# A change to a kernel

A Trainium2 kernel in Tile for eight cores. Each change is traced through the code before it is run; then its result is given, and at the end why.

## The inputs

From the reference program:

~~~python
D_MODEL = 1024
BATCH = 1
SEQ = 512
DEPTH = 2
CHUNK = 64
N_A_LAYERS = DEPTH // 2
N_B_LAYERS = DEPTH - N_A_LAYERS
EPS = 1e-6
MA_HEADS = 8
MA_QK = 64
MA_V = D_MODEL // MA_HEADS
MA_CONV = 4
MA_QK_COLS = 2 * MA_HEADS * MA_QK
MA_PROJ = MA_QK_COLS + 2 * D_MODEL + 2 * MA_HEADS
SB_HEADS = 16
SB_DIM = D_MODEL // SB_HEADS
SB_BLOCK = 128
PEER_HEADS = 8
PEER_NKEYS = 128
PEER_EXPERTS = PEER_NKEYS * PEER_NKEYS
PEER_QDIM = 256
PEER_TOPK = 16
PEER_BLOCK = 128
kernel_name = 'hybrid_mlstm_stickbreaking_peer'
_drawn_inputs = setup_float32
def setup_float32(seed: int = 0) -> dict:
    key = jax.random.key(0)
    ks = jax.random.split(key, 24)
    f32 = jnp.float32
    d = D_MODEL
    def nrm(k, shape, scale):
        return jax.random.normal(k, shape, f32) * scale
    def gain(k, shape):
        return 1.0 + 0.02 * jax.random.normal(k, shape, f32)
    if_base = jnp.concatenate([jnp.zeros((MA_HEADS,), f32), jnp.linspace(3.0, 6.0, MA_HEADS, dtype=f32)])
    return {
        'x': nrm(ks[0], (BATCH, SEQ, d), 1.0),
        'c': nrm(ks[1], (BATCH, d), 1.0),
        'ada_w': nrm(ks[2], (DEPTH, d, 6 * d), 0.5 * d ** -0.5),
        'ada_b': nrm(ks[3], (DEPTH, 6 * d), 0.01),
        'norm_mix_g': gain(ks[4], (DEPTH, d)),
        'norm_ffn_g': gain(ks[5], (DEPTH, d)),
        'ma_w_in': nrm(ks[6], (N_A_LAYERS, d, MA_PROJ), d ** -0.5),
        'ma_conv_w': nrm(ks[7], (N_A_LAYERS, MA_CONV, MA_QK_COLS), MA_CONV ** -0.5),
        'ma_b_if': if_base + nrm(ks[8], (N_A_LAYERS, 2 * MA_HEADS), 0.1),
        'ma_hnorm_g': gain(ks[9], (N_A_LAYERS, MA_HEADS, MA_V)),
        'ma_w_out': nrm(ks[10], (N_A_LAYERS, d, d), d ** -0.5),
        'kv_ada_w': nrm(ks[11], (d, 2 * d), 0.5 * d ** -0.5),
        'kv_ada_b': nrm(ks[12], (2 * d,), 0.01),
        'kv_norm_g': gain(ks[13], (d,)),
        'kv_w': nrm(ks[14], (d, 2 * d), d ** -0.5),
        'k_norm_g': gain(ks[15], (SB_DIM,)),
        'sb_w_q': nrm(ks[16], (N_B_LAYERS, d, d), d ** -0.5),
        'sb_q_norm_g': gain(ks[17], (N_B_LAYERS, SB_DIM)),
        'sb_w_out': nrm(ks[18], (N_B_LAYERS, d, d), d ** -0.5),
        'peer_w_q': nrm(ks[19], (DEPTH, d, PEER_HEADS * PEER_QDIM), d ** -0.5),
        'peer_sub_keys': nrm(ks[20], (DEPTH, 2, PEER_NKEYS, PEER_QDIM // 2), (PEER_QDIM // 2) ** -0.5),
        'peer_u': nrm(ks[21], (DEPTH, PEER_EXPERTS, d), d ** -0.5),
        'peer_v': nrm(ks[22], (DEPTH, PEER_EXPERTS, d), PEER_HEADS ** -0.5),
    }
def setup_float32(seed=0):
    import zlib
    import numpy as np
    out = dict(_drawn_inputs(seed))
    spreads = {}
    factors = {'ada_b': 3.67,
     'norm_mix_g': 7.136,
     'norm_ffn_g': 4.581,
     'ma_hnorm_g': 8.0,
     'kv_ada_b': 8.0,
     'kv_norm_g': 8.0,
     'k_norm_g': 8.0,
     'sb_q_norm_g': 8.0}
    for name, (base, spread) in spreads.items():
        noise = np.random.default_rng([zlib.crc32(name.encode()), seed]).standard_normal(out[name].shape)
        drawn = base * np.exp(spread * noise) if base else spread * noise
        out[name] = __import__('jax').numpy.asarray(drawn.astype(out[name].dtype))
    for name, factor in factors.items():
        out[name] = (out[name] * factor).astype(out[name].dtype)
    return out
def setup_inputs():
    return {k: jnp.asarray(v).astype(jnp.bfloat16) for k, v in setup_float32(0).items()}
~~~

## The kernel

This version passes the check below. Parts that the changes do not touch are left out, as marked.

~~~python
from concourse import mybir, bass
from concourse.kernels.custom_comms.mesh import (
    tile_mesh_allgather_device,
    tile_mesh_alltoall_device,
    tile_mesh_reducescatter_device,
)
DEBUG = False
RG = [list(range(8))]
BF = mybir.dt.bfloat16
F16 = mybir.dt.float16
F32 = mybir.dt.float32
I32 = mybir.dt.int32
ALU = mybir.AluOpType
ACT = mybir.ActivationFunctionType
AX = mybir.AxisListType
EPS = 1e-6
LNEXP = "natural_log_exp_and_others"
GELU = "gelu_and_others"
E8 = ("core_a", "core_b", "hbm")
def input_shard_spec():
    return {
        "kv_ada_w": (None, E8),
        "kv_ada_b": (E8,),
        "ma_hnorm_g": (None, E8, None),
        "sb_w_q": (None, None, E8),
        "peer_u": (None, E8, None),
        "peer_v": (None, E8, None),
    }
def kernel(tc, ins, outs):
    nc = tc.nc
    pid = nc.partition_id()
    V, S, T, P = nc.vector, nc.scalar, nc.tensor, nc.gpsimd
    ld = nc.sync.dma_start
    def dbg(name, ap):
        if DEBUG:
            d = nc.dram_tensor("dbg_" + name, list(ap.shape), ap.dtype)
            nc.sync.dma_start(out=d[tuple(slice(None) for _ in ap.shape)], in_=ap)
    from contextlib import ExitStack
    DI = mybir.DependencyInfo
    NOSYNC = DI(mybir.DependencyClass.NoSync, mybir.DependencyReason.DATA)
    SYNC = DI(mybir.DependencyClass.Sync, mybir.DependencyReason.DATA)
    tabs = {"pre": None, "cur": []}
    def use_set(name):
        p = S.preload_act_table_set(name)
        for i in tabs["cur"]:
            tc.add_manual_dep(p.ins, i.ins.name, NOSYNC, reason="table set order")
        if tabs["pre"] is not None:
            tc.add_manual_dep(p.ins, tabs["pre"].ins.name, NOSYNC, reason="table set order")
        tabs["pre"], tabs["cur"] = p, []
    def tact(*a, **k):
        i = S.activation(*a, **k)
        tc.add_manual_dep(i.ins, tabs["pre"].ins.name, NOSYNC, reason="table set order")
        tabs["cur"].append(i)
        return i
    def behind(i, j):
        tc.add_manual_dep(i.ins, j.ins.name, NOSYNC, reason="issue order")
        return i
    last, nxt = {}, {}
    chain = []
    def bulk(out, in_):
        i = ld(out=out, in_=in_)
        depth = nxt.get("depth", 4)
        if nxt.get("gate"):
            tc.add_manual_dep(i.ins, nxt["gate"].pop().ins.name, SYNC, reason="prefetch after the exchange")
        if len(chain) < depth:
            tc.add_manual_dep(i.ins, last["gs"].ins.name, SYNC, reason="prefetch after the all-gather")
        else:
            tc.add_manual_dep(i.ins, chain[-depth].ins.name, SYNC, reason="prefetch depth")
        chain.append(i)
        return i
    with ExitStack() as top:
# ... lines 72 to 77 left out
        def bank(name, tag, dt=F32, shape=(128, 512)):
            return (ps4 if tag == "mm" else ps).tile(list(shape), dt, name=name, tag=tag)
        stc = const.tile([8, 128], BF, name="stc")
        ld(out=stc[:], in_=ins["c"][0].rearrange("(k p) -> k p", p=128))
        st = const.tile([128, 128], BF, name="st")
        V.memset(st[:], 0.0)
        part_a, part_b, part_1 = bass.ds(pid * 256, 256), bass.ds(pid * 512 + 2048, 512), bass.ds(pid * 768, 768)
        aw = big.tile([128, 8, 1024], BF, name="aw", tag="wq0")
# ... lines 86 to 90 left out
        idf = const.tile([128, 128], F32, name="idf")
        P.memset(idf[:], 0.0)
        P.affine_select(out=idf[:], in_=idf[:], compare_op=ALU.not_equal, fill=1.0, base=0, pattern=[[-1, 128]], channel_multiplier=1)
        idb = const.tile([128, 128], BF, name="idb")
        V.tensor_copy(out=idb[:], in_=idf[:])
        idh = const.tile([128, 128], F16, name="idh")
        V.tensor_copy(out=idh[:], in_=idf[:])
# ... lines 98 to 101 left out
        bif = const.tile([1, 16], BF, name="bif")
        ldp(out=bif[:], in_=ins["ma_b_if"][:, :])
        warm = const.tile([128, 512], BF, name="warm")
        V.memset(warm[:], 0.5)
        def warm_up(n, after=None):
            for _ in range(n):
                pw = bank("pw", "u")
                m = T.matmul(pw[:], lhsT=warm[:, 0:128], rhs=warm[:], start=True, stop=True)
                if after is not None:
                    behind(m, after)
        warm_up(4)
        pair = const.tile([128, 128], F32, name="pair")
        onesf = const.tile([128, 128], F32, name="onesf")
        V.memset(onesf[:], 1.0)
        one_row = onesf[0:1, :]
        one16 = const.tile([1, 512], F16, name="one16")
        V.memset(one16[:], 1.0)
        epsc = const.tile([128, 1], F32, name="epsc")
        V.memset(epsc[:], EPS)
        cols = const.tile([128, 128], F32, name="cols")
        cols2 = const.tile([128, 128], F32, name="cols2")
        adaG = [const.tile([128, 48], F32, name="adaG0"), const.tile([128, 48], F32, name="adaG1")]
        adaK = const.tile([128, 16], F32, name="adaK")
        cs2 = const.tile([128, 8, 2], F16, name="cs2")
        a1k = const.tile([128, 8], F32, name="a1k")
        adaG1 = const.tile([128, 8, 8], F32, name="adaGx")
        kTs = const.tile([128, 2, 2, 128], BF, name="kTs")
        wout = big.tile([128, 8, 1024], BF, name="wout", tag="wout")
        uT = big.tile([128, 8, 2048], BF, name="uT", tag="uT")
        w1 = big.tile([128, 8, 384], BF, name="w1")
        wq1, wkv = w1[:, :, 0:128], w1[:, :, 128:384]
        ws1 = w1[:].bitcast(F16)
        x_own = res.tile([128, 512], F32, name="x_own")
        def u_load(L, t, es):
            for e in es:
                bulk(out=t[:, e, :], in_=ins["peer_u"][L][e * 128 : (e + 1) * 128, :])
        def src(un, e):
            if not isinstance(un, list):
                return un[:, e]
            return un[2][:, e - 11] if e >= 11 else un[e // 8][:, e % 8]
        def u_transpose(un, uT, es, after=None, eng=lambda e: V if e % 2 else S, cafter=None, vafter=None, tags=("u", "u")):
# ... lines 143 to 157 left out
        def ada_cols(wt, nb, bias, name, after=None):
            pa = bank("pa" + name, "u", F32, (128, nb, 2))
            for b in range(nb):
                for k in range(8):
                    m = T.matmul(pa[:, b, :], lhsT=wt[:, k, b * 128 : (b + 1) * 128], rhs=cs2[:, k, :], start=k == 0, stop=k == 7)
                    if after is not None:
                        behind(m, after)
            o = const.tile([128, nb], F32, name="ada_o" + name)
            V.tensor_add(out=o[:], in0=pa[:, :, 0], in1=bias[:, 0:nb])
            last["ada"] = V.tensor_add(out=o[:], in0=o[:], in1=pa[:, :, 1])
            last["pa"] = m
            return o
        def rstd_of(pool, ssq, n, name):
            r = pool.tile(list(ssq.shape), F32, name=name)
            np_ = ssq.shape[0]
            tact(r[:], ssq, ACT.Ln, bias=epsc[0:np_, :], scale=1.0 / n)
            tact(r[:], r[:], ACT.Exp, scale=-0.5)
            return r
        def fill_behind(n, i):
            pw = bank("pw", "t")
            for _ in range(n):
                last["fill"] = behind(T.matmul(pw[:], lhsT=warm[:, 0:128], rhs=warm[:], start=True, stop=True), i)
        mixer_engines = {mybir.EngineType.PE, mybir.EngineType.Activation, mybir.EngineType.DVE}
        def filler(n, tag="t"):
            pw = bank("pw", tag)
            for _ in range(n):
                T.matmul(pw[:], lhsT=warm[:, 0:128], rhs=warm[:], start=True, stop=True)
        def own_norm_T(pool, name, fill=0, mid=None):
            junk = pool.tile([128, 512], F32, name="junk" + name, tag="X0")
            ssq = pool.tile([128, 1], F32, name="ssq" + name, tag="ssq")
# ... lines 188 to 196 left out
            xn = pool.tile([128, 512], F32, name="xn" + name, tag="X1")
            V.tensor_scalar(xn[:], x_own[:], r[:], None, ALU.mult)
            pts = [bank("pT" + name, "mm", F32, (128, 2, 2, 64)) for _ in range(2)]
            for k in range(4):
# ... lines 201 to 204 left out
        def out_proj_residual(pool, yA, w, g, name, after=None):
            py = bank("py" + name, "mm")
            for k in range(8):
                for n in range(2):
                    last["py"] = T.matmul(py[64 * n : 64 * n + 64, :], lhsT=yA[:, k, :], rhs=w[:, k, n * 512 : (n + 1) * 512], start=k == 0, stop=k == 7)
                    if after is not None:
                        behind(last["py"], after)
            tmp = pool.tile([128, 512], F32, name="tmp" + name, tag="X3")
            V.tensor_mul(out=tmp[:], in0=py[:], in1=g[:])
            V.tensor_add(out=x_own[:], in0=x_own[:], in1=tmp[:])
        def v_load(L):
            t = bv.tile([128, 16, 1024], BF, name="vv", tag="vv")
            vs = ins["peer_v"][L].rearrange("(i j) d -> j i d", j=128)
            for i in range(16):
                bulk(out=t[:, i : i + 1, :], in_=vs[:, i : i + 1, :])
            return t
        A = [adaG[0][:], adaG[1][:]]
        rows_d = [nc.dram_tensor("gate_rows%d" % L, [2, 1024], F32) for L in range(2)]
        def gate_rows(L, dep=None, ld=ld):
            g1 = res.tile([128, 512], F32, name="g1_%d" % L, tag="g1")
            g2 = res.tile([128, 1024], F32, name="g2_%d" % L, tag="g2")
            ws = [ld(out=rows_d[L][i].rearrange("(k p) -> p k", p=128), in_=A[L][:, c : c + 8]) for i, c in enumerate((16, 40))]
            if dep is not None:
                for w in ws:
                    tc.add_manual_dep(w.ins, dep.ins.name, SYNC, reason="after the exchange")
            for n in range(2):
                r = ld(out=g1[64 * n : 64 * n + 64, :], in_=rows_d[L][0:1, n * 512 : (n + 1) * 512].to_broadcast([64, 512]))
                tc.add_manual_dep(r.ins, ws[0].ins.name, SYNC, reason="row written")
            r = ld(out=g2[:], in_=rows_d[L][1:2, :].to_broadcast([128, 1024]))
            tc.add_manual_dep(r.ins, ws[1].ins.name, SYNC, reason="row written")
            nxt["g1"], nxt["g2"] = g1, g2
        with tc.sbuf_pool(name="m0", bufs=1) as m0:
            xnat = m0.tile([128, 4, 1024], BF, name="xnat")
# ... lines 238 to 240 left out
            w4 = m0.tile([128, 8, 384], BF, name="w4")
            wg16 = m0.tile([128, 8, 16], BF, name="wg16")
            hng = m0.tile([128, 128], BF, name="hng")
            xob = m0.tile([128, 512], BF, name="xob")
            kn = m0.tile([128, 2, 2, 128], BF, name="kn")
            un0 = bv.tile([128, 16, 1024], BF, name="un0", tag="vv")
            pcc = bank("pcc", "u", BF, (128, 8))
            i_pcc = T.transpose(pcc[:], stc[:], idb[0:8, 0:8])
            ccol = m0.tile([128, 8], F32, name="ccol")
            V.tensor_copy(out=ccol[:], in_=pcc[:])
            sc = m0.tile([128, 8], F32, name="sc")
            i_sc = tact(sc[:], ccol[:], ACT.Exp, scale=-1.0)
            V.tensor_scalar(sc[:], sc[:], 1.0, None, ALU.add)
            V.reciprocal(sc[:], sc[:])
            V.tensor_mul(out=sc[:], in0=sc[:], in1=ccol[:])
# ... lines 256 to 259 left out
            abc = m0.tile([128, 12], F32, name="abc")
# ... lines 261 to 265 left out
            def later(i):
                tc.add_manual_dep(i.ins, last["ada"].ins.name, SYNC, reason="issue order")
                return i
# ... lines 269 to 283 left out
            st2 = const.tile([128, 128], BF, name="st2")
# ... lines 285 to 288 left out
            for h in range(2):
                ldp(out=st2[80:81, 64 * h : 64 * h + 64], in_=ins["sb_q_norm_g"][:, :])
                ldp(out=st2[81:82, 64 * h : 64 * h + 64], in_=ins["k_norm_g"][:].unsqueeze(0))
            headones = const.tile([128, 128], BF, name="headones")
            later(V.memset(headones[:], 0.0))
            for h in range(2):
                later(V.memset(headones[64 * h : 64 * h + 64, 64 * h : 64 * h + 64], 1.0))
            negones = const.tile([128, 128], F16, name="negones")
            later(V.memset(negones[:], -1.0))
            negtri = const.tile([128, 128], F16, name="negtri")
            later(P.affine_select(out=negtri[:], in_=negones[:], compare_op=ALU.is_gt, fill=0.0, base=0, pattern=[[-1, 128]], channel_multiplier=1))
            drop = const.tile([128, 128], F16, name="drop")
            later(P.memset(drop[:], 0.0))
            later(P.affine_select(out=drop[:], in_=drop[:], compare_op=ALU.is_gt, fill=-30000.0, base=0, pattern=[[1, 128]], channel_multiplier=-1))
            strict01 = const.tile([128, 128], F16, name="strict01")
            later(V.memset(strict01[:], 1.0))
            later(P.affine_select(out=strict01[:], in_=strict01[:], compare_op=ALU.is_gt, fill=0.0, base=0, pattern=[[1, 128]], channel_multiplier=-1))
            utri = const.tile([128, 128], F32, name="utri")
            later(P.affine_select(out=utri[:], in_=onesf[:], compare_op=ALU.is_ge, fill=0.0, base=0, pattern=[[1, 128]], channel_multiplier=-1))
            iota_i = const.tile([128, 128], I32, name="iota_i")
            later(P.iota(iota_i[:], pattern=[[1, 128]], base=0, channel_multiplier=0))
            rank_i = const.tile([128, 112], I32, name="rank_i")
            later(P.iota(rank_i[:, 0:64], pattern=[[1, 64]], base=0, channel_multiplier=0))
            later(P.iota(rank_i[:, 64:112].rearrange("p (a b) -> p a b", b=4), pattern=[[16, 12], [1, 4]], base=64, channel_multiplier=0))
            iota8 = const.tile([128, 128, 8], F16, name="iota8")
            later(P.tensor_copy(out=iota8[:], in_=iota_i[:].unsqueeze(2).to_broadcast([128, 128, 8])))
            nhalf = const.tile([128, 1], F32, name="nhalf")
            later(P.memset(nhalf[:], -0.5))
            pc = bank("pc", "t", BF, (128, 128))
            last["pa"] = behind(T.transpose(pc[:], st[:], idb[:]), last["pa"])
            behind(V.tensor_copy(out=cols[:], in_=pc[:]), last["ada"])
            xT = m0.tile([128, 8, 512], BF, name="xT")
            ssq = m0.tile([128, 4], F32, name="ssq0")
            for a in range(4):
                pt = bank("px", "mm", BF, (128, 8, 128))
                for k in range(8):
                    last["px"] = behind(T.transpose(pt[:, k, :], xnat[:, a, k * 128 : (k + 1) * 128], idb[:]), last["pa"])
                jk = m0.tile([128, 1024], BF, name="jk", tag="jk%d" % (a % 2))
                if a % 2:
                    behind(S.copy(out=xT[:, :, a * 128 : (a + 1) * 128], in_=pt[:]), i_sc)
                    behind(V.scalar_tensor_tensor(jk[:], xnat[:, a, :], 1.0, xnat[:, a, :], ALU.mult, ALU.mult, accum_out=ssq[:, a : a + 1]), last["ada"])
                else:
                    behind(V.tensor_copy(out=xT[:, :, a * 128 : (a + 1) * 128], in_=pt[:]), last["ada"])
                    behind(S.activation(jk[:], xnat[:, a, :], ACT.Square, accum_out=ssq[:, a : a + 1]), i_sc)
            rs0 = m0.tile([128, 4], F32, name="rs0")
            lnm = m0.tile([128, 4], F32, name="lnm")
            tact(lnm[:], ssq[:], ACT.Ln, bias=epsc[:], scale=1.0 / 1024.0)
            tact(rs0[:], lnm[:], ACT.Exp, scale=-0.5)
            wgf = m0.tile([128, 8, 2], F32, name="wgf")
            later(V.tensor_copy(out=wgf[:, :, 0:1], in_=wg16[:, :, bass.ds(pid, 1)]))
            later(V.tensor_copy(out=wgf[:, :, 1:2], in_=wg16[:, :, bass.ds(pid + 8, 1)]))
            gb = m0.tile([1, 2], F32, name="gbias")
            later(V.tensor_copy(out=gb[:, 0:1], in_=bif[:, bass.ds(pid, 1)]))
            later(V.tensor_copy(out=gb[:, 1:2], in_=bif[:, bass.ds(pid + 8, 1)]))
            lnc = m0.tile([128, 1], F32, name="lnc")
            V.memset(lnc[:], -2.772588722239781)
            qkp = m0.tile([128, 515], F32, name="qkp")
            v1 = m0.tile([128, 4, 129], F16, name="v1")
            V.memset(v1[:, :, 128:129], 1.0)
            zrow = m0.tile([128, 512], F32, name="zrow", tag="ce")
            later(P.memset(zrow[:], 0.0))
            cmask = m0.tile([128, 128], F32, name="cmask")
            later(P.memset(cmask[:], 0.0))
            later(P.affine_select(out=cmask[:], in_=cmask[:], compare_op=ALU.is_ge, fill=1e30, base=0, pattern=[[1, 128]], channel_multiplier=-1))
            m0_sched = tc.manual_schedule(engines=mixer_engines)
            m0_sched.__enter__()
            filler(4)
            gs = m0.tile([128, 8], F32, name="gs")
            last["gs"] = V.scalar_tensor_tensor(gs[:], A0[:, 8:16], 1.0, cols[:, 16:24], ALU.add, ALU.mult)
            u_load(0, un0, range(8))
            wo0 = ins["ma_w_out"][0].rearrange("(k p) e -> p k e", p=128)
            for k in range(8):
                bulk(out=wout[:, k : k + 1, :], in_=wo0[:, k : k + 1, :])
            wgx = m0.tile([128, 8, 2], F32, name="wgx")
            V.tensor_mul(out=wgx[:], in0=wgf[:], in1=gs[:].unsqueeze(2).to_broadcast([128, 8, 2]))
            wsum = m0.tile([128, 1], F32, name="wsum")
            wg4 = m0.tile([128, 8, 4], F16, name="wg4")
            V.tensor_copy(out=wg4[:, :, 0:2], in_=wgx[:])
            V.tensor_sub(out=wg4[:, :, 2:4], in0=wgx[:], in1=wg4[:, :, 0:2])
            sh16 = m0.tile([128, 8], F16, name="sh16")
            V.tensor_copy(out=sh16[:], in_=A0[:, 0:8])
            w4s = m0.tile([128, 8, 384], F16, name="w4s")
            def scale(k, c0, c1, eng):
                if eng is S:
                    S.activation(w4s[:, k, c0:c1], w4[:, k, c0:c1], ACT.Copy, scale=gs[:, k : k + 1])
                else:
                    V.tensor_scalar(w4s[:, k, c0:c1], w4[:, k, c0:c1], gs[:, k : k + 1], None, ALU.mult)
            pgb = bank("pgb", "u", F32, (1, 2))
            for k in range(8):
                T.matmul(pgb[:], lhsT=A0[:, k : k + 1], rhs=wgf[:, k, :], start=k == 0, stop=k == 7)
            pR = bank("pR", "u")
            for a in range(4):
                T.matmul(pR[:, a * 128 : (a + 1) * 128], lhsT=rs0[:, a : a + 1].to_broadcast([128, 128]), rhs=idf[:], start=True, stop=True)
            Rb = m0.tile([128, 512], F32, name="Rb")
            S.copy(out=Rb[:], in_=pR[:])
            pg = bank("pg", "t", F32, (128, 4, 4))
            for a in range(4):
                for k in range(8):
                    T.matmul(pg[:, a, :], lhsT=xT[:, k, a * 128 : (a + 1) * 128], rhs=wg4[:, k, :], start=k == 0, stop=k == 7)
            gbr = m0.tile([1, 2], F32, name="gbr")
            V.tensor_add(out=gbr[:], in0=gb[:], in1=pgb[:])
            pgB = bank("pgB", "u", F32, (128, 2))
            T.matmul(pgB[:], lhsT=one_row, rhs=gbr[:], start=True, stop=True)
            for k in range(8):
                scale(k, 0, 128, V)
            pbq = bank("pbq", "u", F32, (128, 1))
            for k in range(8):
                T.matmul(pbq[:], lhsT=w4[:, k, 0:128], rhs=sh16[:, k : k + 1], start=k == 0, stop=k == 7)
            pq = bank("pq", "mm")
            for k in range(8):
                T.matmul(pq[:], lhsT=w4s[:, k, 0:128], rhs=xT[:, k, :], start=k == 0, stop=k == 7)
            g4 = m0.tile([128, 4, 4], F32, name="g4")
            V.tensor_mul(out=g4[:], in0=pg[:], in1=rs0[:].unsqueeze(2).to_broadcast([128, 4, 4]))
            gt = m0.tile([128, 4, 2], F32, name="gt")
            V.tensor_add(out=gt[:], in0=g4[:, :, 0:2], in1=g4[:, :, 2:4])
            V.tensor_add(out=gt[:], in0=gt[:], in1=pgB[:].unsqueeze(1).to_broadcast([128, 4, 2]))
            ft = gt[:, :, 1]
            fe = m0.tile([128, 4], F32, name="fe")
            S.activation(fe[:], ft, ACT.Abs)
            tact(fe[:], fe[:], ACT.Exp, scale=-1.0)
            tact(fe[:], fe[:], ACT.Ln, bias=1.0)
            V.reduce_sum(wsum[:], cols[:, 64:68], axis=AX.X)
            V.tensor_scalar(qkp[:, 0:3], pbq[:].to_broadcast([128, 3]), -1.0, None, ALU.mult)
            V.tensor_mul(out=wsum[:], in0=wsum[:], in1=pbq[:])
            for k in (0, 1, 2, 3):
                scale(k, 128, 384, V)
            for k in (4, 5):
                scale(k, 128, 384, S)
            lf = m0.tile([128, 4], F32, name="lf")
            V.scalar_tensor_tensor(lf[:], ft, 0.0, fe[:], ALU.min, ALU.subtract)
            pF = bank("pF", "t", F32, (128, 4))
            T.matmul(pF[:], lhsT=utri[:], rhs=lf[:], start=True, stop=False)
            for b in range(3):
                T.matmul(pF[:, b + 1 : 4], lhsT=onesf[:], rhs=lf[:, b : b + 1].to_broadcast([128, 3 - b]), start=False, stop=b == 2)
            V.tensor_mul(out=qkp[:, 3:515], in0=pq[:], in1=Rb[:])
            cv = m0.tile([128, 512], F32, name="cv")
            V.tensor_scalar(cv[:], qkp[:, 0:512], cols[:, 64:65], wsum[:], ALU.mult, ALU.add)
            Fc = m0.tile([128, 4], F32, name="Fc")
            V.tensor_copy(out=Fc[:], in_=pF[:])
            gcol = m0.tile([128, 4], F32, name="gcol")
            V.tensor_sub(out=gcol[:], in0=gt[:, :, 0], in1=Fc[:])
            pG = bank("pGb", "t")
            for a in range(4):
                T.matmul(pG[:, a * 128 : (a + 1) * 128], lhsT=gcol[:, a : a + 1].to_broadcast([128, 128]), rhs=idf[:], start=True, stop=True)
            pab = bank("pab", "u", F32, (128, 4, 2))
            for b in range(4):
                for k in range(8):
                    T.matmul(pab[:, b, :], lhsT=aw[:, k, 256 + b * 128 : 384 + b * 128], rhs=cs2[:, k, :], start=k == 0, stop=k == 7)
            for i in range(1, 3):
                V.scalar_tensor_tensor(cv[:], qkp[:, i : i + 512], cols[:, 64 + i : 65 + i], cv[:], ALU.mult, ALU.add)
            for k in (6, 7):
                scale(k, 128, 384, S)
            Mb = m0.tile([128, 512], F32, name="Mb")
            V.tensor_tensor_scan(Mb[:], zrow[:], pG[:], 0.0, ALU.add, ALU.max)
            V.scalar_tensor_tensor(cv[:], qkp[:, 3:515], cols[:, 67:68], cv[:], ALU.mult, ALU.add)
            ce = m0.tile([128, 512], F32, name="ce", tag="ce")
            V.tensor_scalar(ce[:], cv[:], -44.0, None, ALU.max)
            dg = m0.tile([128, 4, 128], F32, name="dg")
            P.tensor_add(out=dg[:], in0=Mb[:].rearrange("p (a t) -> p a t", t=128), in1=cmask[:].unsqueeze(1).to_broadcast([128, 4, 128]))
            Ds = [m0.tile([128, 512 - a * 128], F32, name="D%d" % a, tag=["jk0", "jk1", "D2", "D3"][a]) for a in range(4)]
            V.tensor_copy(out=x_own[:], in_=xob[:])
            a0b = m0.tile([128, 4], F32, name="a0b")
            V.tensor_add(out=a0b[:], in0=pab[:, :, 0], in1=abc[:, 2:6])
            V.tensor_add(out=a0b[:], in0=a0b[:], in1=pab[:, :, 1])
            tile_mesh_allgather_device(tc, adaG[0][:, 16:48].rearrange("p (r b) -> p r b", b=4), a0b[:], "R p f -> S p R f", replica_groups=RG)
            gate_rows(0, ld=ldp)
            so = m0.tile([128, 4, 128], F32, name="so")
            def vo_evac(a, pv, j):
                V.scalar_tensor_tensor(v1[:, a, 0:128], pv[:, j, 0:128], rs0[:, a : a + 1], Bv[:, 0:128], ALU.mult, ALU.add)
                V.scalar_tensor_tensor(so[:, a, :], pv[:, j, 128:256], rs0[:, a : a + 1], Bv[:, 128:256], ALU.mult, ALU.add)
            pB = bank("pB", "u", F32, (128, 256))
            for k in range(8):
                T.matmul(pB[:], lhsT=sh16[:, k : k + 1].to_broadcast([128, 128]), rhs=w4[:, k, 128:384], start=k == 0, stop=k == 7)
            Bv = m0.tile([128, 256], F32, name="Bv")
            S.copy(out=Bv[:], in_=pB[:])
            pvs = []
            for a2 in range(2):
                pv = bank("pv", "mm", F32, (128, 2, 256))
                pvs.append(pv)
                for j in range(2):
                    a = 2 * a2 + j
                    for k in range(8):
                        last["pv"] = T.matmul(pv[:, j, :], lhsT=xT[:, k, a * 128 : (a + 1) * 128], rhs=w4s[:, k, 128:384], start=k == 0, stop=k == 7)
            tact(Ds[0][:, 128:512], Mb[:, 128:], ACT.Exp, bias=gcol[:, 0:1], scale=-1.0)
            tact(ce[:], ce[:], ACT.Exp, scale=-1.0)
            tact(ce[:], ce[:], ACT.Ln, bias=1.0)
            tact(ce[:], ce[:], ACT.Exp, scale=-1.0)
            pMc = bank("pMc", "t", F32, (128, 4))
            for a in range(4):
                T.matmul(pMc[:, a : a + 1], lhsT=Mb[0:1, a * 128 : (a + 1) * 128], rhs=one_row[:, 0:1], start=True, stop=True)
            for a in range(2):
                vo_evac(a, pvs[0], a)
            qT = m0.tile([64, 512], F16, name="qT")
            kT = m0.tile([64, 512], F16, name="kT")
            V.tensor_mul(out=kT[:], in0=cv[64:128, :], in1=ce[64:128, :])
            V.tensor_mul(out=qT[:], in0=cv[0:64, :], in1=ce[0:64, :])
            for a in range(2):
                vo_evac(2 + a, pvs[1], a)
            V.tensor_scalar(so[:], so[:], -1.0, 44.0, ALU.mult, ALU.min)
            dbg("qT", qT[:])
            dbg("kT", kT[:])
            for a in range(4):
                w = 512 - a * 128
                tact(Ds[a][:, 0:128], dg[:, a, :], ACT.Exp, bias=gcol[:, a : a + 1], scale=-1.0)
                if a in (1, 2):
                    tact(Ds[a][:, 128:w], Mb[:, (a + 1) * 128 :], ACT.Exp, bias=gcol[:, a : a + 1], scale=-1.0)
            Ws = []
            for a in range(4):
                w = 512 - a * 128
                pS = bank("pS", "mm")
                T.matmul(pS[:, 0:w], lhsT=kT[:, a * 128 : (a + 1) * 128], rhs=qT[:, a * 128 : 512], start=True, stop=True)
                W = m0.tile([128, w], F16, name="W%d" % a)
                V.scalar_tensor_tensor(W[:], pS[:, 0:w], 1.0 / 128.0, Ds[a][:], ALU.mult, ALU.mult)
                Ws.append(W)
            u_transpose(un0, uT, range(0, 1), eng=lambda e: S)
            mcol = m0.tile([128, 4], F32, name="mcol")
            V.tensor_add(out=mcol[:], in0=Fc[:], in1=pMc[:])
            emc = m0.tile([128, 4], F32, name="emc")
            tact(emc[:], mcol[:], ACT.Exp, bias=lnc[:], scale=-1.0)
            tact(so[:], so[:], ACT.Exp)
            tact(so[:], so[:], ACT.Ln, bias=1.0)
            tact(so[:], so[:], ACT.Exp, scale=-1.0)
            P.tensor_mul(out=so[:], in0=so[:], in1=hng[:].unsqueeze(1).to_broadcast([128, 4, 128]))
            yT = m0.tile([128, 8, 64], F16, name="yT")
            pns = [bank("pn", "mm", F32, (128, 2, 129)) for _ in range(2)]
            for b in range(4):
                for a in range(b + 1):
                    T.matmul(pns[b // 2][:, b % 2, :], lhsT=Ws[a][:, (b - a) * 128 : (b - a + 1) * 128], rhs=v1[:, a, :], start=a == 0, stop=a == b)
            den = m0.tile([128, 4], F32, name="den")
            for j in range(2):
                V.tensor_copy(out=den[:, 2 * j : 2 * j + 2], in_=pns[j][:, :, 128])
            rec = m0.tile([128, 4], F32, name="rec")
            V.scalar_tensor_tensor(rec[:], den[:], -1.0, den[:], ALU.mult, ALU.max)
            V.tensor_max(out=rec[:], in0=rec[:], in1=emc[:])
            V.reciprocal(rec[:], rec[:])
            u_transpose(un0, uT, range(1, 3), eng=lambda e: V)
            sq = m0.tile([128, 4], F32, name="sq")
            filler(3, "u")
            for b in range(4):
                jk2 = m0.tile([128, 128], F32, name="jk2", tag="jk2")
                S.activation(jk2[:], pns[b // 2][:, b % 2, 0:128], ACT.Square, scale=rec[:, b : b + 1], accum_out=sq[:, b : b + 1])
            tact(sq[:], sq[:], ACT.Ln, bias=epsc[:], scale=1.0 / 128.0)
            tact(sq[:], sq[:], ACT.Exp, scale=-0.5)
            V.tensor_mul(out=rec[:], in0=rec[:], in1=sq[:])
            pyTs = [bank("pyT", "t", F16, (128, 256)) for _ in range(2)]
            for b in range(4):
                yb = m0.tile([128, 128], F16, name="yb%d" % b)
                V.scalar_tensor_tensor(yb[:], pns[b // 2][:, b % 2, 0:128], rec[:, b : b + 1], so[:, b, :], ALU.mult, ALU.mult)
                last["pyT"] = T.transpose(pyTs[b // 2][:, (b % 2) * 128 : (b % 2 + 1) * 128], yb[:], idh[:])
                if b in (2, 3):
                    j = b - 2
                    V.tensor_copy(out=yT[:, 4 * j : 4 * j + 4].rearrange("p r t -> p (r t)"), in_=pyTs[j][:])
            dbg("yT", yT[:])
            yA = m0.tile([128, 8, 64], F16, name="yA")
            tile_mesh_alltoall_device(tc, yA[:], yT[:], replica_groups=RG)
            pc2 = bank("pc2", "t", BF, (128, 128))
# ... lines 545 to 553 left out
            wqh = big.tile([128, 8, 256], BF, name="wqh", tag="wq0")
            bulk(out=wqh[:], in_=ins["peer_w_q"][0].rearrange("(k p) e -> p k e", p=128)[:, :, bass.ds(pid * 256, 256)])
            aw1 = big.tile([128, 8, 1024], BF, name="aw1", tag="wq1")
# ... lines 557 to 565 left out
            def ada1(b0, b1, after):
                for b in range(b0, b1):
                    for k in range(8):
                        m = behind(T.matmul(pa1[:, b, :], lhsT=aw1[:, k, b * 128 : (b + 1) * 128], rhs=cs2[:, k, :], start=k == 0, stop=k == 7), after)
                return m
# ... lines 571 to 573 left out
        def peer(L, wq, uT, vv, mid, after_p, after_q, before2, tail, next_set):
            with tc.sbuf_pool(name="p%d" % L, bufs=1) as p:
                kT = kTs[:, L]
                gs2 = p.tile([128, 8], F32, name="gs2")
                V.scalar_tensor_tensor(gs2[:], A[L][:, 32:40], 1.0, cols2[:, 32 + 8 * L : 40 + 8 * L], ALU.add, ALU.mult)
                pT = own_norm_T(p, "f%d" % L, 2 if L == 0 else 5, None if L else mid)
                use_set(GELU)
                h2 = p.tile([128, 8, 64], F16, name="h2")
# ... lines 582 to 584 left out
                h2f = p.tile([128, 2, 2, 64], F32, name="h2f", tag="X3")
                V.tensor_mul(out=h2f[:], in0=pT[0][:], in1=gv[:, 0:2].unsqueeze(3).to_broadcast([128, 2, 2, 64]))
                V.tensor_add(out=h2v[:, 0:2], in0=h2f[:], in1=sv[:, 0:2].unsqueeze(3).to_broadcast([128, 2, 2, 64]))
                for n in range(2):
                    last["h2v"] = V.tensor_scalar(h2v[:, 2, n], pT[1][:, 0, n], gs2[:, n * 4 + 2 : n * 4 + 3], A[L][:, 26 + n * 4 : 27 + n * 4], ALU.mult, ALU.add)
                for k in range(3, 4):
                    for n in range(2):
                        last["h2s"] = S.activation(h2v[:, k, n], pT[1][:, k - 2, n], ACT.Identity, scale=gs2[:, n * 4 + k : n * 4 + k + 1], bias=A[L][:, 24 + n * 4 + k : 25 + n * 4 + k])
                hG = p.tile([128, 8, 8, 64], F16, name="hG", tag="hG")
                tile_mesh_allgather_device(tc, hG[:].rearrange("p r k t -> p r (k t)"), h2[:].rearrange("p k t -> p (k t)"), "R p f -> S p R f", replica_groups=RG)
                dbg("h2_%d" % L, h2[:])
                with tc.manual_schedule(engines={mybir.EngineType.PE, mybir.EngineType.Activation}):
                    qT = p.tile([128, 16, 64], F16, name="qTp", tag="X2")
                    pSs = [bank("pSp", "t", F32, (128, 4, 128)) for _ in range(2)]
                    def scores():
                        for hh in range(2):
                            for c in range(4):
                                for s in range(2):
                                    T.matmul(pSs[c // 2][64 * hh : 64 * hh + 64, (c % 2) * 2 + s, :], lhsT=qT[:, hh * 8 + c * 2 + s, :], rhs=kT[:, s, :], start=True, stop=True)
                    pqs = [bank("pqp", "mm") for _ in range(2)]
                    if L == 0:
                        after_p(-1)
                        qx = p.tile([128, 8, 2, 64], F16, name="qx", tag="X3")
# ... lines 608 to 621 left out
                    act = p.tile([128, 16, 4, 8, 16], F16, name="act")
                    def phase1(i0, i1, pre=lambda i: None):
                        for i in range(i0, i1):
                            pre(i)
                            pa = bank("pact", "mm", F32, (128, 512))
                            for k in range(8):
                                T.matmul(pa[:].rearrange("p (r t) -> p r t", t=64), lhsT=uT[:, k, i * 128 : (i + 1) * 128], rhs=hG[:, :, k, :], start=k == 0, stop=k == 7)
                            tact(act[:, i].rearrange("p k r t -> p r k t"), pa[:].rearrange("p (r k t) -> p r k t", r=8, k=4), ACT.Gelu)
                    phase1(0, 1 if L else 2, after_p)
                    scores()
                    phase1(1 if L else 2, 5 if L else 6, after_p)
                    sp = p.tile([128, 8, 128], F32, name="sp", tag="X0")
                    sp2 = p.tile([128, 8, 128], F32, name="sp2", tag="X1")
                    vt = p.tile([128, 8, 16], F32, name="vt")
                    for g in range(2):
                        V.scalar_tensor_tensor(sp[:, 4 * g : 4 * g + 4].bitcast(I32), pSs[g][:].bitcast(I32), -128, iota_i[:].unsqueeze(1).to_broadcast([128, 4, 128]), ALU.bitwise_and, ALU.bitwise_or)
                        for c in range(4 * g, 4 * g + 4):
                            V.max(vt[:, c, 0:8], sp[:, c, :])
                            V.match_replace(sp2[:, c, :], vt[:, c, 0:8], sp[:, c, :], -3e38)
                            V.max(vt[:, c, 8:16], sp2[:, c, :])
                    v4 = vt[:].rearrange("p (c s) a -> p c s a", s=2)
                    cand = p.tile([128, 4, 112], F32, name="cand", tag="X2")
# ... lines 644 to 646 left out
                    c2 = p.tile([128, 4, 112], F32, name="c2", tag="X3")
                    w = p.tile([128, 4, 16], F32, name="w")
                    for c in range(4):
                        V.max(w[:, c, 0:8], cand[:, c, :])
                        V.match_replace(c2[:, c, :], w[:, c, 0:8], cand[:, c, :], -3e38)
                        V.max(w[:, c, 8:16], c2[:, c, :])
                    ii = p.tile([128, 2, 16, 4], I32, name="ii")
                    V.tensor_single_scalar(ii[:].rearrange("p s a c -> p c s a"), v4.bitcast(I32), 127, ALU.bitwise_and)
                    ih = p.tile([128, 2, 16, 4], F16, name="ih")
                    V.tensor_copy(out=ih[:], in_=ii[:])
                    ai = p.tile([128, 2, 16, 4], I32, name="ai")
# ... lines 658 to 660 left out
                    ah = p.tile([128, 2, 64], F16, name="ah")
                    V.tensor_copy(out=ah[:].rearrange("p s (k c) -> p s k c", c=4), in_=ai[:])
                    cat = p.tile([128, 3, 64], F16, name="cat")
                    d = p.tile([128, 4, 16], F32, name="d")
                    V.tensor_sub(out=d[:], in0=w[:], in1=w[:, :, 0:1].to_broadcast([128, 4, 16]))
                    tact(d[:], d[:], ACT.Tanh, scale=0.5)
                    first = 10 if L else 11
                    phase1(5 if L else 6, first - 1, after_p)
                    for s in range(2):
                        oh = p.tile([128, 16, 64], F16, name="oh", tag="X%d" % s)
# ... lines 671 to 676 left out
                    e1 = p.tile([128, 4, 16], F32, name="e1")
                    V.tensor_scalar(e1[:], d[:], -1.0, 1.0, ALU.mult, ALU.add)
                    V.reciprocal(e1[:], e1[:])
                    V.scalar_tensor_tensor(d[:], d[:], 1.0, e1[:], ALU.add, ALU.mult)
                    z = p.tile([128, 4], F32, name="z")
                    V.reduce_sum(z[:], d[:], axis=AX.X)
# ... lines 683 to 689 left out
                    sc = p.tile([128, 3, 64], F16, name="scT")
                    V.tensor_copy(out=sc[:], in_=pc[:])
                    Gr, Gss, Gpair = [], {}, []
                    def gates(g, after=None):
                        pc_, q2 = g // 2, g % 2
                        if not q2:
                            Gss[pc_] = p.tile([128, 8, 16, 16], F16, name="Gs", tag="Gs%d" % (pc_ % 2))
                        Gs = Gss[pc_]
                        ts = slice(g * 8, g * 8 + 8)
                        Aq = p.tile([128, 128, 8], F16, name="Aq", tag="X%d" % (2 * q2))
                        Bq = p.tile([128, 128, 8], F16, name="Bq", tag="X%d" % (2 * q2 + 1))
# ... lines 701 to 711 left out
                        if q2:
                            if pc_ % 2 == 0:
                                Gpair.append(p.tile([128, 2, 8, 16, 16], F16, name="Gr%d" % pc_, tag="Gr%d" % pc_))
                            G = Gpair[-1][:, pc_ % 2]
# ... lines 716 to 725 left out
                def weigh(k):
                    W = act[:, :, k]
                    for i0 in range(0, 16, 4):
                        last["w"] = V.tensor_mul(out=W[:, i0 : i0 + 4], in0=W[:, i0 : i0 + 4], in1=Gr[k].rearrange("p r i t -> p i r t")[:, i0 : i0 + 4])
# ... lines 730 to 732 left out
                D = p.tile([128, 512], F16, name="D")
                for k in range(4):
                    W = act[:, :, k]
                    for n in range(2):
# ... lines 737 to 746 left out
                        pt = p.tile([128, 512], F16, name="pt", tag="pt%d" % n)
                        last["pt"] = V.tensor_mul(out=pt[:], in0=po[:], in1=nxt["g2"][:, n * 512 : (n + 1) * 512])
                        if k == 0 and n == 1:
                            behind(last["pt"], w1_end)
                        tile_mesh_reducescatter_device(tc, D[64 * n + 16 * k : 64 * n + 16 * k + 16, :], pt[:], "R (S a) n -> S a n", replica_groups=RG, op=ALU.add)
                    tail(p, k, D)
                dbg("D%d" % L, D[:])
        kvw = ins["kv_w"][:, :].rearrange("(k p) e -> p k e", p=128)
        def after_q0():
            nxt["v"] = v_load(0)
            tile_mesh_allgather_device(tc, adaG1[:], a1k[:], "R p f -> S p R f", replica_groups=RG)
            V.tensor_copy(out=adaG[1][:].rearrange("p (r b) -> p r b", b=6), in_=adaG1[:, :, 0:6])
            V.tensor_copy(out=adaK[:].rearrange("p (r b) -> p r b", b=2), in_=adaG1[:, :, 6:8])
            nxt["un"] = [big.tile([128, 8, 1024], BF, name="un1%d" % i, tag="wq%d" % i) for i in range(2)]
            for i in range(2):
                for e in range(3 if i else 8):
                    bulk(out=nxt["un"][i][:, e, :], in_=ins["peer_u"][1][(i * 8 + e) * 128 : (i * 8 + e + 1) * 128, :])
        def fold1(p):
            gq = res.tile([128, 8], F32, name="gq")
            gqi = V.scalar_tensor_tensor(gq[:], A[1][:, 8:16], 1.0, cols[:, 24:32], ALU.add, ALU.mult)
            gk = res.tile([128, 8], F32, name="gk")
            gki = V.scalar_tensor_tensor(gk[:], adaK[:, 8:16], 1.0, cols2[:, 48:56], ALU.add, ALU.mult)
            for i in (gqi, gki):
                behind(i, last["pt"])
            shq = res.tile([128, 8], F16, name="shq")
            V.tensor_copy(out=shq[:], in_=A[1][:, 0:8])
            shk = res.tile([128, 8], F16, name="shk")
# ... lines 774 to 779 left out
            brow1 = res.tile([1, 384], F16, name="brow1")
            S.copy(out=brow1[:], in_=pb1[:])
            for k in range(8):
                V.tensor_scalar(ws1[:, k, 0:128], wq1[:, k, :], gq[:, k : k + 1], None, ALU.mult)
                V.tensor_scalar(ws1[:, k, 128:384], wkv[:, k, :], gk[:, k : k + 1], None, ALU.mult)
            qg = res.tile([128, 1], F32, name="qg")
            V.tensor_scalar(qg[:], cols2[:, 80:81], 0.125, None, ALU.mult)
            nxt["m1"] = (brow1, qg)
            nxt["uT1"] = big.tile([128, 8, 2048], BF, name="uT_1", tag="uT")
        def tail0(p, k, D):
            if k == 3:
                V.tensor_add(out=x_own[:], in0=x_own[:], in1=D[:])
                dbg("x0p", x_own[:])
        def u0_mid(pm):
            fill_behind(2, ada1(5, 8, pm))
            for b0, b1, bias in ((0, 6, cols[:, 6:12]), (6, 8, cols2[:, 12:14])):
                V.tensor_add(out=a1k[:, b0:b1], in0=pa1[:, b0:b1, 0], in1=bias)
                V.tensor_add(out=a1k[:, b0:b1], in0=a1k[:, b0:b1], in1=pa1[:, b0:b1, 1])
        def u0_step(i):
# ... lines 799 to 803 left out
            if i == 3:
# ... lines 805 to 807 left out
                nxt["wout"] = big.tile([128, 8, 1024], BF, name="wout_1", tag="wout")
# ... lines 809 to 815 left out
        with tc.sbuf_pool(name="m1", bufs=1) as m1:
            pT = own_norm_T(m1, "m1", 5, lambda pm: fill_behind(5, pm))
            xh = m1.tile([128, 8, 64], F16, name="xh")
# ... lines 819 to 821 left out
            xG = m1.tile([128, 8, 8, 64], F16, name="xG")
# ... lines 823 to 830 left out
            def proj(j, k0, k1):
                for k in range(k0, k1):
                    last["proj"] = T.matmul(pps[j][:].rearrange("p (r t) -> p r t", t=64), lhsT=ws1[:, k, j * 128 : (j + 1) * 128], rhs=xG[:, :, k, :], start=False, stop=k == 7)
# ... lines 834 to 836 left out
            unc = m1.tile([128, 5, 1024], BF, name="unc")
# ... lines 838 to 840 left out
            wq1_ = [big.tile([128, 4, 2048], BF, name="wq_1%d" % i, tag="wq%d" % i) for i in range(2)]
# ... lines 842 to 846 left out
            for j in range(2):
                pp = pps[j]
                sq = m1.tile([128, 512], BF, name="sq%d" % j)
# ... lines 850 to 854 left out
                rs = m1.tile([128, 512], F32, name="rsq%d" % j)
                tact(rs[:], pss[:], ACT.Ln, bias=epsc[:], scale=1.0 / 64.0)
                tact(rs[:], rs[:], ACT.Exp, scale=-0.5)
                o = m1.tile([128, 512], F16, name="qkT%d" % j)
                V.scalar_tensor_tensor(o[:], pp[:], cols2[:, 81:82] if j else qg[:], rs[:], ALU.mult, ALU.mult)
                qkT.append(o)
            use_set("softplus")
            vT = m1.tile([128, 512], F16, name="vT")
# ... lines 863 to 868 left out
            def drops(i):
                pz.append(bank("pz", "t" if i % 3 == 1 else "mm"))
                o = 0
                for j, (h, a) in enumerate(packs[i]):
                    home[h, a] = (i, o)
                    T.matmul(pz[i][:, o : o + 128], lhsT=idh[:], rhs=drop[:], start=j == 0, stop=False, skip_group_check=True)
                    o += 512 - 128 * a
            def zs(i):
                w = width[i % 3]
                sp.append(m1.tile([128, 512], F16, name="sp%d" % i))
                ls.append(m1.tile([128, 512], F16, name="ls%d" % i))
                spf = m1.tile([128, 512], F32, name="spf%d" % i)
                aT.append(m1.tile([128, 512], F16, name="aT%d" % i))
                for h, a in packs[i]:
                    o = home[h, a][1]
                    hp = slice(64 * h, 64 * h + 64)
                    for c0, c1 in ((0, 128), (128, 512 - 128 * a)):
                        if c1 > c0:
                            T.matmul(pz[i][:, o + c0 : o + c1], lhsT=qkT[1][hp, a * 128 : (a + 1) * 128], rhs=qkT[0][hp, a * 128 + c0 : a * 128 + c1], start=False, stop=True, skip_group_check=True)
                tact(spf[:, 0:w], pz[i][:, 0:w], ACT.Softplus)
                V.tensor_sub(out=ls[i][:, 0:w], in0=pz[i][:, 0:w], in1=spf[:, 0:w])
                (V if i < 3 else P).tensor_copy(out=sp[i][:, 0:w], in_=spf[:, 0:w])
# ... lines 891 to 902 left out
            vn = m1.tile([128, 4, 128], F16, name="vn")
# ... lines 904 to 915 left out
            for i in range(6):
                tact(aT[i][:, 0 : width[i % 3]], pz[i][:, 0 : width[i % 3]], ACT.Exp)
            po = bank("po1", "mm")
            for h in range(2):
# ... lines 920 to 922 left out
            oT = m1.tile([128, 8, 64], F16, name="oT")
            V.tensor_copy(out=oT[:].rearrange("p r t -> p (r t)"), in_=po[:])
            dbg("oT", oT[:])
            oA = m1.tile([128, 8, 64], F16, name="oA")
# ... lines 927 to 934 left out
        def tail1(f, k, D):
            if k % 2 == 0:
                return
            hb = k // 2
            xo = f.tile([64, 512], BF, name="xo%d" % hb, tag="X%d" % hb)
            for n in range(2):
                r = slice(64 * n + 32 * hb, 64 * n + 32 * hb + 32)
                V.tensor_add(out=xo[32 * n : 32 * n + 32, :], in0=x_own[r, :], in1=D[r, :])
            xa = f.tile([64, 8, 512], BF, name="xall%d" % hb, tag=["hG", "Gr0"][hb])
            tile_mesh_allgather_device(tc, xa[:], xo[:], "R p f -> S p R f", replica_groups=RG)
            for n in range(2):
                (nc.scalar if n else nc.sync).dma_start(out=outs[0][0].rearrange("(r h t) (n f) -> h n t r f", h=2, t=32, n=2)[hb, n], in_=xa[32 * n : 32 * n + 32])
        peer(1, wq1_, nxt["uT1"], lambda: v1_, lambda: None, lambda i: None, lambda: None, lambda p: None, tail1, LNEXP)
~~~

## The check

Each version is built for the chip and then run in the instruction-level simulator with its race detector on. The run must end, and the outputs must be finite and agree with the reference within bounds. A version can fail by a data race, a semaphore race, a deadlock, NaN or inf, wrong values, a read of memory that it has not written, or a refusal by the build. The simulator fills memory that was never written with NaN and refuses most reads of bytes that still belong to an earlier tile. Tile gives a tile its slot at its first write; tiles of one tag take their slots in the order in which the code first writes them, while other ready work may be reordered; a deadlock over slots is found when the kernel is built.

## Change 1, to the kernel above

~~~diff
--- before.py
+++ after.py
@@ -345,7 +345,7 @@
             qkp = m0.tile([128, 515], F32, name="qkp")
             v1 = m0.tile([128, 4, 129], F16, name="v1")
             V.memset(v1[:, :, 128:129], 1.0)
-            zrow = m0.tile([128, 512], F32, name="zrow", tag="ce")
+            zrow = m0.tile([128, 512], F32, name="zrow")
             later(P.memset(zrow[:], 0.0))
             cmask = m0.tile([128, 128], F32, name="cmask")
             later(P.memset(cmask[:], 0.0))
@@ -438,11 +438,11 @@
                 V.scalar_tensor_tensor(cv[:], qkp[:, i : i + 512], cols[:, 64 + i : 65 + i], cv[:], ALU.mult, ALU.add)
             for k in (6, 7):
                 scale(k, 128, 384, S)
+            V.scalar_tensor_tensor(cv[:], qkp[:, 3:515], cols[:, 67:68], cv[:], ALU.mult, ALU.add)
+            ce = m0.tile([128, 512], F32, name="ce")
+            V.tensor_scalar(ce[:], cv[:], -44.0, None, ALU.max)
             Mb = m0.tile([128, 512], F32, name="Mb")
             V.tensor_tensor_scan(Mb[:], zrow[:], pG[:], 0.0, ALU.add, ALU.max)
-            V.scalar_tensor_tensor(cv[:], qkp[:, 3:515], cols[:, 67:68], cv[:], ALU.mult, ALU.add)
-            ce = m0.tile([128, 512], F32, name="ce", tag="ce")
-            V.tensor_scalar(ce[:], cv[:], -44.0, None, ALU.max)
             dg = m0.tile([128, 4, 128], F32, name="dg")
             P.tensor_add(out=dg[:], in0=Mb[:].rearrange("p (a t) -> p a t", t=128), in1=cmask[:].unsqueeze(1).to_broadcast([128, 4, 128]))
             Ds = [m0.tile([128, 512 - a * 128], F32, name="D%d" % a, tag=["jk0", "jk1", "D2", "D3"][a]) for a in range(4)]
@@ -459,6 +459,9 @@
             pB = bank("pB", "u", F32, (128, 256))
             for k in range(8):
                 T.matmul(pB[:], lhsT=sh16[:, k : k + 1].to_broadcast([128, 128]), rhs=w4[:, k, 128:384], start=k == 0, stop=k == 7)
+            tact(ce[:], ce[:], ACT.Exp, scale=-1.0)
+            tact(ce[:], ce[:], ACT.Ln, bias=1.0)
+            tact(ce[:], ce[:], ACT.Exp, scale=-1.0)
             Bv = m0.tile([128, 256], F32, name="Bv")
             S.copy(out=Bv[:], in_=pB[:])
             pvs = []
@@ -470,18 +473,15 @@
                     for k in range(8):
                         last["pv"] = T.matmul(pv[:, j, :], lhsT=xT[:, k, a * 128 : (a + 1) * 128], rhs=w4s[:, k, 128:384], start=k == 0, stop=k == 7)
             tact(Ds[0][:, 128:512], Mb[:, 128:], ACT.Exp, bias=gcol[:, 0:1], scale=-1.0)
-            tact(ce[:], ce[:], ACT.Exp, scale=-1.0)
-            tact(ce[:], ce[:], ACT.Ln, bias=1.0)
-            tact(ce[:], ce[:], ACT.Exp, scale=-1.0)
             pMc = bank("pMc", "t", F32, (128, 4))
             for a in range(4):
                 T.matmul(pMc[:, a : a + 1], lhsT=Mb[0:1, a * 128 : (a + 1) * 128], rhs=one_row[:, 0:1], start=True, stop=True)
-            for a in range(2):
-                vo_evac(a, pvs[0], a)
             qT = m0.tile([64, 512], F16, name="qT")
             kT = m0.tile([64, 512], F16, name="kT")
             V.tensor_mul(out=kT[:], in0=cv[64:128, :], in1=ce[64:128, :])
             V.tensor_mul(out=qT[:], in0=cv[0:64, :], in1=ce[0:64, :])
+            for a in range(2):
+                vo_evac(a, pvs[0], a)
             for a in range(2):
                 vo_evac(2 + a, pvs[1], a)
             V.tensor_scalar(so[:], so[:], -1.0, 44.0, ALU.mult, ALU.min)
~~~

### Trace

1. Hunks in diff order.
 - Hunk 1: `zrow` loses `tag="ce"`, so its tag in pool `m0` becomes its own name (bufs=1, 2048 bytes per partition).
 - Hunk 2: the last conv step on `cv` and the clamp into `ce` move ahead of the scan into `Mb`; `ce` loses its explicit tag.
 - Hunk 3: three `tact` calls on `ce` are added after the `pB` matmuls, before `Bv`'s copy on ScalarE.
 - Hunk 4: those calls go from after `Ds[0]`. `vo_evac(0..1, pvs[0])` moves behind the `kT` and `qT` multiplies on VectorE.

2. Slot of `zrow` and `ce`. Before, one slot served both: `zrow` written by `P.memset`, read by `V.tensor_tensor_scan(Mb[:], zrow[:], ...)`, then `ce` written. Now `ce` is first written before that scan. Would `ce` wait for a reader that stands behind it on the same in-order engine? With one shared slot it would. The new tags are `zrow` and `ce`, two slots, and no other printed tile in `m0` has either name, so `ce` has no release to wait for.

3. Space. Growth is 2048 bytes in `m0`. The printed `m0` tiles come to: `xnat` 8192, `w4` 6144, `xT` 8192, `w4s` 6144, `jk0`+`jk1` 4096, `D2`+`D3` 1536, `qkp` 2060, `v1` 1032, six 2048-byte tiles (`Rb`, `cv`, `Mb`, `ce`, `dg`, `so`) 12288, `W` tiles 2560, `qT`+`kT` 2048, `yT`+`yA` 2048, and `xob`, `kn`, `Bv`, `hng`, `wg16`, `cmask`, `jk2`, `yb` 5632. That is 61972 bytes, plus roughly 1 KiB of small columns; with `zrow` about 65.1 KB.
 The later pool `p0` holds `hG` 8192, `act` 16384, `Gs` 8192, the two `Gr` pairs 16384, X0 to X3 12288, `D`+`pt` 3072, `h2` 1024 and small ones near 3600, about 69.1 KB. It opens after `m0` closes, over the same outer pools. So on printed lines `m0` is still not the peak. Left-out `m0` lines prevent an exact total.

4. `cv` and `ce` values. The steps run tap 0, then `for i in range(1, 3)`, then tap 3 with `cols[:, 67:68]`, then the clamp. `Mb` neither reads nor writes `cv`, `qkp` or `ce`, so the swap leaves all operands complete. All three tiles are SBUF F32 starting at partition 0, and the instructions are unchanged. The same-engine read after write still needs a semaphore by the Trainium skill (VectorE's DRAIN is no visibility fence); Tile records both accesses and emits it.

5. Does delaying `Mb` strand anyone? `pG` (tag "t") is held until the scan. Between the `pG` matmuls and the scan, VectorE needs only `qkp`, `cols` and `cv`, all produced earlier, so it reaches the scan without any later PE or ScalarE result. `dg` on GpSimd, `Ds[0]` on ScalarE and the `pMc` matmuls all read `Mb` later in code order. `zrow` is written by `later(P.memset(...))`, before the scan.

6. ScalarE. Order is now the `scale(6..7)` calls, then exp, ln, exp on `ce`, `Bv`, `Ds[0]`. The first Exp waits for VectorE's clamp, which stands before `x_own`, `a0b` and the exchange. Could VectorE need `Bv` before the clamp? `Bv` is first read in `vo_evac`, well after. `pB` (tag "u") is merely released later; the `ce` chain needs nothing from PE that follows `pB`, so no loop forms. Set order: `tact` uses the current `tabs["pre"]`, and no `use_set` call is printed between the old and new places; Copy is in every table set according to the Trainium skill.

7. VectorE, PSUM "mm". Now `kT`, `qT`, `vo_evac` 0, 1, 2, 3, then the `so` clamp. `kT` waits for the last Exp on `ce`. ScalarE reaches it from `ce` alone. For a=0, `pS` may need the slot of `pvs[0]`, released by `vo_evac(1)`; that VectorE work waits for `pv`, `Bv`, `rs0`, not for `pS`. The first `W` read of `pS` follows all four evacuations. For a=3 the slot comes from an earlier `pS` freed by `W` 0 or from `pvs[1]`, both earlier on VectorE. PE finishes both `pv` groups before the `pS` matmuls, so the chain only runs forward.

8. Data of `v1` and `so`. `vo_evac` writes `v1[:, a, 0:128]` and `so[:, a, :]` for a=0..3 before the `so` clamp and before the `pns` matmuls read `v1`. Nothing between old and new places reads either. `kT` reads `cv[64:128]` and `ce[64:128]`, the same start quadrant, after the final Exp.

9. Weighing. No printed line shows a cycle, an unwritten read or an altered value. The riskiest new access is the early write of `ce` while `zrow` is still to be read; the line `zrow = m0.tile([128, 512], F32, name="zrow")` closes it by giving a separate slot. The residual doubt is the 2 KiB beside the left-out tiles. A pass is forecast.

Verdict before the run: it passes the check (chance of passing: 93 in 100).

### Result

The version passed the check.

## Why change 1 passed

A near version deadlocked:

~~~text
concourse.bass_interp.DeadlockException: Deadlock detected!
Tile ce_550 (needed by I-551, InstTensorScalarPtr from kernel.py::443) is waiting for a slot of tag 'ce' (without tag= or offset=, a tile's tag is its name) of pool 'm0' (bufs=1); all of that tag's slots are held by zrow_355.
If the tiles on a line above must be live at the same time, raise bufs= for their tag or give some of them another tag.
Core 0, ins I-553, InstTensorScalarPtr from kernel.py::445 deadlocked waiting for instruction I-551, InstTensorScalarPtr from kernel.py::443 to start in instruction I-553
[cut]
~~~

From that version to this one:

~~~diff
--- before.py
+++ after.py
@@ -346,5 +346,5 @@
             v1 = m0.tile([128, 4, 129], F16, name="v1")
             V.memset(v1[:, :, 128:129], 1.0)
-            zrow = m0.tile([128, 512], F32, name="zrow", tag="ce")
+            zrow = m0.tile([128, 512], F32, name="zrow")
             later(P.memset(zrow[:], 0.0))
             cmask = m0.tile([128, 128], F32, name="cmask")
~~~

The order could most easily have broken where change 1 puts the clamp `V.tensor_scalar(ce[:], cv[:], -44.0, None, ALU.max)`, the first write of `ce`, ahead of `V.tensor_tensor_scan(Mb[:], zrow[:], pG[:], 0.0, ALU.add, ALU.max)`, the only printed reader of `zrow`. Both stand on VectorE, inside `m0_sched`, whose `mixer_engines` name DVE.

The near version has the same order but keeps `tag="ce"` on `zrow`. Its message says `ce_550`, needed by I-551, waits for the slot of tag 'ce' (bufs=1) held by `zrow_355`, and that I-553 waits for I-551 to start. Counted from line 438, where change 1's second hunk starts, line 443 (I-551) is the clamp and line 445 (I-553) is the scan; the near version differs by one line replaced in place, so the line numbers are the same. So `zrow` is released only after its reader, and the reader stands behind the write that needs the slot.

The line `zrow = m0.tile([128, 512], F32, name="zrow")` removes this: the message states that a tile without tag= or offset= takes its name as tag, so `ce` and `zrow` have a slot each.

The deciding rule comes from the message and the printed order: a write that needs a slot must not precede, on an engine kept in order, the last reader of the slot's holder. The old kernel shared the slot safely, because the scan stood before the clamp.

The other moves keep every producer ahead of its reader.

The trace in hindsight. The forecast was right, and step 2 decided it: "With one shared slot it would" is exactly what the near version's message shows. Recounted, step 3's printed tiles in `m0` do add up to 61972 bytes, and `p0`'s to about 69.1 KB. Step 2 calls the engine in-order without naming the manual schedule over `mixer_engines`. Steps 3 and 7 lean on left-out lines: other `m0` tiles, and the number of "mm" banks, which step 7 covers by cases. The pass settles the doubt about the extra 2 KiB and about the moved evacuations for this build and the simulator; no run on a chip is shown.

To carry over. When a tile's first write moves earlier on an engine kept in program order, check which tile holds its tag's slot and whether that tile's last reader still stands ahead of the write; with bufs=1 a reader behind it is a deadlock unless the tags differ.
